# A change to a kernel

A Trainium2 kernel in raw Bass. Each change is traced through the code before it is run; then its result is given, and at the end why.

## The inputs

From the reference program:

~~~python
D_MODEL = 1024
BATCH = 1
SEQ = 1024
DEPTH = 1
GRID_W = 64
CTX_LEN = 256
EPS = 1e-6
HY_WIDTH = D_MODEL // 2
HY_ORDER = 2
SHORT_CONV = 3
FILT_BANDS = 8
FILT_EMB = 1 + 2 * FILT_BANDS
FILT_HIDDEN = 64
DECAY_TARGET = 1e-2
FAST_DECAY_PCT = 0.3
SLOW_DECAY_PCT = 1.5
NA_HEADS = 8
NA_HEAD_DIM = 64
NA_WIDTH = NA_HEADS * NA_HEAD_DIM
NA_WIN_H = 8
NA_WIN_W = 16
NA_COL_BLOCK = 16
NA_COL_BAND = 32
N_EXPERTS = 16
EC_CAPACITY = 2
D_FF_EXPERT = 2816
COL_Q = 3 * HY_WIDTH
COL_K = COL_Q + NA_WIDTH
COL_V = COL_K + NA_WIDTH
COL_G_HY = COL_V + NA_WIDTH
COL_G_NA = COL_G_HY + D_MODEL
P_IN = COL_G_NA + D_MODEL
kernel_name = 'hybrid_hyena_natten_ec_dit_block'
~~~

The reference program's inputs, by name, type and shape:

~~~text
x: float32 [1, 1024, 1024]
c: float32 [1, 1024]
ctx: float32 [1, 256, 1024]
c_ctx: float32 [1024]
w_mod: float32 [1, 1024, 6144]
b_mod: float32 [1, 6144]
norm1_g: float32 [1, 1024]
norm2_g: float32 [1, 1024]
w_in: float32 [1, 1024, 5120]
b_in: float32 [1, 5120]
hy_short_w: float32 [1, 3, 1536]
hy_short_b: float32 [1, 1536]
hy_skip: float32 [1, 2, 512]
filt_w1: float32 [1, 17, 64]
filt_b1: float32 [1, 64]
filt_w2: float32 [1, 64, 64]
filt_b2: float32 [1, 64]
filt_w3: float32 [1, 64, 2048]
filt_freq: float32 [1, 64]
na_rpb: float32 [1, 8, 15, 31]
w_branch_hy: float32 [1, 512, 1024]
w_branch_na: float32 [1, 512, 1024]
w_out: float32 [1, 1024, 1024]
w_router: float32 [1, 1024, 16]
w_gate: float32 [1, 16, 1024, 2816]
w_up: float32 [1, 16, 1024, 2816]
w_down: float32 [1, 16, 2816, 1024]
final_g: float32 [1024]
~~~

## The kernel

This version passes the check below. Parts that the changes do not touch are left out, as marked.

~~~python
import math
from contextlib import ExitStack
import numpy as np
import concourse.bass as bass
from concourse import mybir
F32 = mybir.dt.float32
F32R = mybir.dt.float32r
U32 = mybir.dt.uint32
ALU = mybir.AluOpType
ACT = mybir.ActivationFunctionType
AX_X = mybir.AxisListType.X
P = 128
T = 1024
D = 1024
CTX = 256
W = T + CTX
KD = D // P
TT = T // P
NT = W // P
EPS = 1e-6
HY = 512
HEADS, HD = 8, 64
GRID_W = 64
ROWS = T // GRID_W
WIN_H, WIN_W = 8, 16
E_N, CAP, FF = 16, 128, 2816
# ... lines 27 to 34 left out
MOD_CHUNKS = 6 * D // 512
MOD_EARLY = 2 * D // 512
# ... lines 37 to 41 left out
class Tally:
    def __init__(self, eng, step):
        self.eng, self.sem, self.done, self.turn = eng, step.sem, step.done, 0
# ... lines 45 to 49 left out
    def wait(self, but=0):
        self.eng.wait_ge(self.sem, self.turn + self.done - but)
    def then_wait(self, ins):
        self.inc(ins)
        self.wait()
    def enter(self, i, per):
        self.start, self.per = self.done, per
        self.turn = i * per
    def leave(self, turns):
        assert self.done - self.start == self.per, (self.done - self.start, self.per)
        self.done, self.turn = self.start + turns * self.per, 0
        self.step.done = self.done
# ... lines 62 to 64 left out
class Maker:
    def __init__(self, nc, ctx, phase=""):
        self.nc, self.ctx, self.phase = nc, ctx, phase
    def sb(self, name, shape, dt=F32, side="left"):
        return self.ctx.enter_context(self.nc.sbuf_tensor(self.phase + name, shape, dt, side=side))
    def psum(self, name, shape):
        return self.ctx.enter_context(self.nc.psum_tensor(self.phase + name, shape, F32))
    def sem(self, name):
        return self.ctx.enter_context(self.nc.semaphore(name))
def inverse_root(dve, dt, act_sqrt, var, root, inv, tmp):
    act_sqrt()
    dt.then_wait(dve.reciprocal(inv, root))
    dt.then_wait(dve.tensor_tensor(tmp, var, inv, ALU.mult))
    dt.then_wait(dve.tensor_tensor(tmp, tmp, inv, ALU.mult))
    dt.then_wait(dve.tensor_scalar(tmp, tmp, -0.5, 1.5, ALU.mult, ALU.add))
    dt.then_wait(dve.tensor_tensor(inv, inv, tmp, ALU.mult))
SEG_HY, SEG_Q, SEG_K, SEG_V, SEG_G = (0, 6), (6, 2), (8, 2), (10, 2), (12, 8)
N_UNITS = 12
N_BLOCKS = 2 * D // P
QUARTER = 256
BANKS = 7
LATE = MOD_CHUNKS - MOD_EARLY
PIECES = 4
def norm_and_project(nc, sems, a, keep, values):
    h_hi, h_lo, par, ident, c_silu = keep["h_hi"], keep["h_lo"], keep["par"], keep["ident"], keep["c_silu"]
    NC = MOD_EARLY
    with ExitStack() as ctx:
        m = Maker(nc, ctx, "proj_")
# ... lines 93 to 98 left out
        with ExitStack() as first:
            f = Maker(nc, first, "norm_")
            arg, turns = (f.sb(n, [FC, T]) for n in ("arg", "turns"))
            mod_rows_sb = f.sb("mod_row", [2, NC, 512])
# ... lines 103 to 108 left out
            par_rows = f.sb("par_rows", [N_PAR, P])
            c_col = f.sb("c_col", [P, 2, KD])
            ss, var, root, inv, tmp = (f.sb(n, [P, NT]) for n in ("ss", "var", "root", "inv", "tmp"))
            f.sb("room", [P, 2112])
            w_early = f.sb("w_mod", [P, PIECES, 2, 512])
            x_raw = f.sb("x_raw", [P, NT, D], side="right")
            ps_early = f.psum("ps_mod", [P, 2, 512])
# ... lines 116 to 132 stand in the diff
        x_in = [sems(f"x_in{n}") for n in range(3)]
        mlp_ps, mlp_arg, mlp_sin = (sems(n) for n in ("mlp_ps", "mlp_arg", "mlp_sin"))
        silu_ready, piece_used = sems("silu_ready"), sems("w_mod_piece_used")
        turned_in, stats_done = sems("columns_turned"), sems("stats_done")
        xn_ready, xt_done, full_ready, lo_done = (
            sems(n) for n in ("xn_ready", "xt_done", "full_ready", "h_lo_done"))
        cols_ready, var_ready = sems("cols_ready"), sems("var_ready")
        hi_ready, lo_ready, z_done, evacuated, conv_ready = (
            sems(n) for n in ("w_hi_ready", "w_lo_ready", "z_done", "evacuated", "conv_ready"))
# ... lines 142 to 146 left out
        g_hi_ready, g_lo_ready, g_kept = (sems(n) for n in ("g_hi_ready", "g_lo_ready", "g_kept"))
        b_mod_in, mod_used, mod_out = (sems(n) for n in ("b_late_in", "mod_used", "mod_out"))
# ... lines 149 to 153 left out
        V_AT = first_use[-1]
        BLOCKS_AT = 2
        def blocks(u):
            b = 2 * (u - BLOCKS_AT)
            return range(b, b + 2) if 0 <= b < N_BLOCKS else range(0)
        def chunk(u):
            return u - 1 if 1 <= u <= LATE else None
        def bank(u, c, th):
            return first_use[u] + (2 * th + c if u == 0 else 2 * c + th)
        with nc.Block() as block:
            @block.sync
            def _(sp):
# ... lines 166 to 178 left out
                def load_block(b):
                    if b < N_BLOCKS:
                        if b >= 2:
                            sp.wait_ge(g_lo_ready, b - 1)
                        sp.dma_start(g_raw[:, b % 2], g_src[SEG_G[0] * CH_UNIT + b]).then_inc(g_in[b % 2], 16)
# ... lines 184 to 187 left out
                def load_b_mod(n):
                    if n:
                        sp.wait_ge(mod_out, 16 * n)
                    sp.dma_start(mod_row[:], a["b_mod"].rearrange("(n o c) -> n o c", o=1, c=512)[NC + n]
# ... lines 192 to 194 left out
                sp.dma_start(ident[:], a["ident"]).then_inc(small_in, 16)
# ... lines 196 to 200 left out
                sp.dma_start(x_raw[:, TT:NT, :], ctx_src).then_inc(x_in[2], 16)
# ... lines 202 to 212 left out
                for u in range(SEG_V[0]):
                    load(u + 2)
                    if u == BLOCKS_AT - 1:
# ... lines 216 to 219 left out
                        sp.dma_start(bv_rows[:], bass.AP(a["b_in"].tensor, 5 * 512, [[0, P], [1, 512]])).then_inc(bv_in, 16)
                    n = chunk(u)
                    for c in range(CH_UNIT):
                        for b in blocks(u)[c:c + 1]:
                            load_block(b + 2)
                        if n is not None:
                            for q in (2 * c + 2, 2 * c + 3):
                                if PIECES * n + q < PIECES * LATE:
# ... lines 228 to 236 left out
            def _(pool):
                u_d = a["u_d"].rearrange("(c p) t -> c p t", p=P)
                qk_d = a["qk_d"].rearrange("(c p) t -> c p t", p=P)
                def keep_block(b):
                    pool.wait_ge(g_lo_ready, b + 1)
                    pool.dma_start(a["gw_d"][b], g_parts[:].bitcast(F32)).then_inc(g_kept, 16)
                def keep_mod(n):
                    pool.wait_ge(mod_row_ready, NC + n + 1)
                    pool.dma_start(a["mod_d"][0:1, (NC + n) * 512:(NC + n + 1) * 512], mod_row[:]
                                   ).then_inc(mod_out, 16)
                def keep_unit(u, c):
# ... lines 248 to 250 left out
                    elif u < SEG_V[0]:
                        cols = T if u < SEG_K[0] else W
                        pool.wait_ge(evacuated, first_use[u] + (2 * c + 2 if cols == T else 5))
# ... lines 254 to 264 left out
                pool.wait_ge(g_kept, 16 * N_BLOCKS)
                pool.wait_ge(mod_out, 16 * LATE)
            @block.tensor
            def _(pe):
# ... lines 269 to 272 left out
                def turn(n):
# ... lines 274 to 288 left out
                def bank_free(n):
                    if n >= BANKS:
                        pe.wait_ge(evacuated, n - BANKS + 1)
# ... lines 292 to 331 left out
                pe.transpose(ps_col[:, 0:N_PAR], par_rows[:], ident[0:N_PAR, 0:N_PAR]).then_inc(turned_in, 1)
# ... lines 333 to 354 left out
                pe.wait_ge(xn_ready, NT)
# ... lines 356 to 388 left out
            def _(act):
# ... lines 390 to 394 left out
                def split_block(b):
                    act.wait_ge(g_in[b % 2], 16 * (b // 2) + 16)
                    if b:
                        act.wait_ge(g_kept, 16 * b)
                    act.activation(g_parts[:, 0], g_raw[:, b % 2], ACT.Copy).then_inc(g_hi_ready, 1)
                def evacuate(n, out, bias, scale=1.0):
                    act.wait_ge(z_done, n + 1)
                    act.activation(out, ps[:, n % BANKS, :], ACT.Identity, bias=bias, scale=scale
                                   ).then_inc(evacuated, 1)
# ... lines 404 to 429 left out
                for t in range(NT):
# ... lines 431 to 434 left out
                    act.activation(h_full[:].rearrange("p a b -> p (a b)"), x_raw[:, t, :], ACT.Square,
                                   accum_out=ss[:, t:t + 1]).then_inc(stats_done, 1)
# ... lines 437 to 449 left out
                for u in range(1, SEG_V[0]):
# ... lines 451 to 453 left out
                    for c in range(CH_UNIT):
# ... lines 455 to 464 left out
                        else:
                            act.wait_ge(stored[c], 16 * u)
                            if u < SEG_K[0]:
                                x = ch - CH_UNIT * SEG_Q[0]
                                bias, scale = q_bias[:, x:x + 1], HD ** -0.5
                            else:
                                bias, scale = par[:, C_BIN + ch:C_BIN + ch + 1], 1.0
                            for th in range(2):
                                evacuate(bank(u, c, th), stage[:, c, th * 512:(th + 1) * 512], bias, scale)
                    if u >= SEG_K[0]:
# ... lines 475 to 480 left out
                        ins.then_inc(evacuated, 1)
                split(N_UNITS - 1)
            @block.vector
            def _(dve):
                dt = Tally(dve, keep["dve_step"])
                def sine_argument(layer):
# ... lines 487 to 493 left out
                    dt.then_wait(dve.tensor_scalar(turns[:], arg[:], 1.0 / (2.0 * math.pi), ROUND, ALU.mult, ALU.add))
                    dt.then_wait(dve.tensor_scalar(turns[:], turns[:], -ROUND, None, ALU.add))
                    dt.then_wait(dve.scalar_tensor_tensor(out=arg[:], in0=turns[:], scalar=-TWO_PI_HI, in1=arg[:],
                                                          op0=ALU.mult, op1=ALU.add))
                    dt.then_wait(dve.scalar_tensor_tensor(out=arg[:], in0=turns[:], scalar=-TWO_PI_LO, in1=arg[:],
                                                          op0=ALU.mult, op1=ALU.add))
                    dve.tensor_scalar(arg[:], arg[:], 3.1415925, -3.1415925, ALU.min, ALU.max).then_inc(mlp_arg, 1)
                def early_row(n):
                    dve.wait_ge(piece_used, PIECES * n + PIECES)
                    dve.tensor_tensor(mod_rows_sb[:, n, :], ps_early[0:2, n % 2, :], mod_rows_sb[:, n, :], ALU.add
# ... lines 504 to 507 left out
                def low(n):
                    k, g = fills[n]
                    t0, nt, _ = groups[g]
                    cols = slice(t0 * P, (t0 + nt) * P)
# ... lines 512 to 518 left out
                def split_block(b):
                    dve.wait_ge(g_hi_ready, b + 1)
                    dve.tensor_tensor(g_parts[:, 1], g_raw[:, b % 2], g_parts[:, 0].bitcast(F32), ALU.subtract
                                      ).then_inc(g_lo_ready, 1)
                def fold(n, q):
# ... lines 524 to 526 left out
                    for r in range(2):
                        k = 2 * q + r
                        by = c_silu[:, k, 0:1]
                        if k:
                            dt.wait()
                            ins = dve.scalar_tensor_tensor(out=folded[:, n % 2], in0=w_mod[:, q % 2, r, :], scalar=by,
                                                           in1=folded[:, n % 2], op0=ALU.mult, op1=ALU.add)
# ... lines 534 to 537 left out
                    dve.sem_inc(mod_used, 1)
                def add_b_mod(n):
                    dve.wait_ge(mod_done, n + 1)
                    dve.wait_ge(b_mod_in, 16 * n + 16)
                    dve.tensor_tensor(mod_row[:], ps_mod[0:1, :], mod_row[:], ALU.add).then_inc(mod_row_ready, 1)
                def convolve(u, c):
                    ch = CH_UNIT * u + c
                    def w(j):
                        at = C_SW + 12 * j + ch
                        return par[:, at:at + 1]
                    dve.wait_ge(evacuated, bank(u, c, 1) + 1)
                    if u:
                        dve.wait_ge(stored[c], 16 * u)
                    dt.then_wait(dve.tensor_scalar(conv[:, c], z_pad[:, c, 1:T + 1], w(1),
                                                   par[:, C_SB + ch:C_SB + ch + 1], ALU.mult, ALU.add))
                    dt.then_wait(dve.scalar_tensor_tensor(out=conv[:, c], in0=z_pad[:, c, 0:T], scalar=w(0),
                                                          in1=conv[:, c], op0=ALU.mult, op1=ALU.add))
                    dve.scalar_tensor_tensor(out=conv[:, c], in0=z_pad[:, c, 2:T + 2], scalar=w(2),
                                             in1=conv[:, c], op0=ALU.mult, op1=ALU.add).then_inc(conv_ready, 1)
# ... lines 557 to 559 left out
                for layer in range(2):
                    dt.then_wait(dve.tensor_tensor(mlp_col[:, 3 + layer:4 + layer], mlp_col[:, 0:1],
                                                   mlp_col[:, 1 + layer:2 + layer], ALU.mult))
                sine_argument(0)
                dve.wait_ge(stats_done, NT)
                dve.tensor_scalar(var[:], ss[:], 1.0 / D, EPS, ALU.mult, ALU.add).then_inc(var_ready, 1)
                inverse_root(dve, dt, lambda: dve.wait_ge(stats_done, NT + 1), var[:], root[:], inv[:], tmp[:])
# ... lines 567 to 571 left out
                for t in range(4, NT):
# ... lines 573 to 575 left out
                dve.tensor_scalar(q_bias[:], par[:, C_BIN + 12:C_BIN + 16], HD ** -0.5, None, ALU.mult
# ... lines 577 to 584 left out
                for j in range(2):
                    ins = dve.scalar_tensor_tensor(out=scale_col[:, j, :], in0=col[:, 1, j, :], scalar=1.0,
                                                   in1=par[:, C_NORM1:C_BIN], op0=ALU.add, op1=ALU.mult)
# ... lines 588 to 598 left out
                for u in range(1, SEG_V[0]):
# ... lines 600 to 606 left out
                                low(x)
                        if u < SEG_Q[0]:
                            convolve(u, c)
                        if n is not None:
                            fold(n, 2 * c)
                            fold(n, 2 * c + 1)
                    if chunk(u - 1) is not None:
# ... lines 614 to 623 stand in the diff
    return rs[0], rs[1] + WIN_H - rs[0]
T_ROWS = 14
T_MIN = -6
HALF = P // 2
CTX0 = 5 * P
def attend(nc, sems, a, keep, v_tok):
    ident = keep["ident"]
    with ExitStack() as ctx:
        m = Maker(nc, ctx, "attn_")
        q_raw = m.sb("q_raw", [P, 2, T])
        k_raw = m.sb("k_raw", [P, 2, W])
        q_two = m.sb("q_two", [P, 2, T], F32R)
        k_hi, k_lo = m.sb("k_hi", [P, 2, W], F32R), m.sb("k_lo", [P, 2, W], F32R)
        t_raw = m.sb("t_raw", [P, 2, T_ROWS, GRID_W])
        table = m.sb("table", [P, 2, T_ROWS, GRID_W])
        edged = m.sb("edged", [P, 2, WIN_H + 1, GRID_W])
        mask = m.sb("mask", [P, GRID_W])
        score = m.sb("score", [P, 2, (WIN_H + 1) * GRID_W])
# ... lines 642 to 649 stand in the diff
        ps_o = m.psum("ps_o", [P, 2, 512])
        qk_in, t_in = ([sems(f"{n}{s}") for s in range(2)] for n in ("qk_in", "t_in"))
        mask_in = sems("mask_in")
        q_high, k_high, q_split, k_split, tables, scored, max_ready, exps, turned = (
            sems(n) for n in ("q_high", "k_high", "q_split", "k_split", "tables", "scored", "max_ready", "exps", "turned"))
# ... lines 655 to 665 stand in the diff
            if n % 2:
                out.append((4, r0 // 2 + 4))
            return out
        with nc.Block() as block:
            @block.sync
            def _(sp):
                qk = a["qk_d"].rearrange("(w g p) t -> w g p t", w=2, p=HD)
                sp.dma_start(mask[:], a["na_mask"]).then_inc(mask_in, 16)
                rpb = a["rpb"]
                for g in range(HEADS):
                    hh = g % 2
# ... lines 677 to 679 left out
                    for half in range(2):
                        rows = slice(half * HALF, (half + 1) * HALF)
                        sp.dma_start(q_raw[rows, hh], qk[0, g][:, 0:T]).then_inc(qk_in[hh], 16)
                        sp.dma_start(k_raw[rows, hh], qk[1, g]).then_inc(qk_in[hh], 16)
                    if g >= 2:
                        sp.wait_ge(tables, g - 1)
                    for half in range(2):
                        src = bass.AP(rpb.tensor, (g * 15 + 1 - half) * P + 1, [[1, GRID_W], [P, T_ROWS], [1, GRID_W]])
                        sp.dma_start(t_raw[half * HALF:(half + 1) * HALF, hh], src).then_inc(t_in[hh], 16)
# ... lines 689 to 700 stand in the diff
            def _(pe):
                pe.sem_inc(scored, 1)
                pe.sem_inc(turned, 2)
                pe.sem_inc(filled, 2)
                def turn_probs(j, n):
                    pe.wait_ge(exps, UNITS * j + n + 3)
                    pe.wait_ge(copied, UNITS * j + n + 1)
                    for b, _ in blocks(n % TT) + [(5, 0), (6, 0)]:
                        mm = pe.transpose(ps_t[:, b // 4, (b % 4) * P:(b % 4 + 1) * P],
                                          prob[:, n % 2, b * P:(b + 1) * P], ident[:])
                    mm.then_inc(turned, 1)
                def scores(j, s):
                    i, hh = s % TT, s // TT
                    r0, rows = key_rows(i)
                    if i == 0:
                        pe.wait_ge(k_split, 4 * j + 2 * hh + 2)
                        pe.wait_ge(q_split, 2 * j + hh + 1)
                    cols = [(0, r0 * GRID_W, 512), (512, T, CTX)]
                    if rows > WIN_H:
                        cols = [(0, r0 * GRID_W, 512), (512, r0 * GRID_W + 512, GRID_W), (576, T, CTX)]
                    pe.wait_ge(exps, UNITS * j + s + 1)
                    for o, c, w in cols:
                        for x, k in enumerate((k_hi, k_lo)):
# ... lines 724 to 746 stand in the diff
                    elif s < 2 and before:
# ... lines 748 to 769 stand in the diff
                act.sem_inc(exps, 2)
                act.sem_inc(copied, 1)
                act.wait_ge(zeros, 1)
                def high(hh, which):
                    if which:
                        cols = slice((which - 1) * W // 2, which * W // 2)
                        act.activation(k_hi[:, hh, cols], k_raw[:, hh, cols], ACT.Copy).then_inc(k_high, 1)
                    else:
                        act.activation(q_two[:, hh], q_raw[:, hh], ACT.Copy).then_inc(q_high, 1)
                act.wait_ge(qk_in[0], 64)
                high(0, 0)
                high(0, 1)
                high(0, 2)
# ... lines 783 to 792 stand in the diff
                        "p (b q) -> p b q", q=P), ACT.Copy).then_inc(copied, 1)
                def exponentials(j, s):
                    n, w = s, key_rows(s % TT)[1] * GRID_W
# ... lines 796 to 812 stand in the diff
                    elif s < 2 and before:
# ... lines 814 to 824 stand in the diff
            def _(dve):
                dt = Tally(dve, keep["dve_step"])
                dve.sem_inc(used, 2)
                dve.memset(prob[:, :, 9 * GRID_W:CTX0], 0.0).then_inc(zeros, 1)
                dve.memset(keep["w3"][FC:P, :], 0.0)
                dve.memset(keep["h2"][FC:P, :], 0.0)
                dve.memset(edged[0:HALF, :, WIN_H], NEG)
                dve.memset(edged[HALF:P, :, 0], NEG)
                dve.wait_ge(mask_in, 16)
                def low_q(turn, hh):
                    dve.wait_ge(q_high, 2 * turn + hh + 1)
                    dve.tensor_tensor(q_two[HALF:P, hh], q_raw[HALF:P, hh], q_two[HALF:P, hh].bitcast(F32),
                                      ALU.subtract).then_inc(q_split, 1)
                def low_k(turn, hh, half):
                    cols = slice(half * W // 2, (half + 1) * W // 2)
                    dve.wait_ge(k_high, 4 * turn + 2 * hh + half + 1)
                    dve.tensor_tensor(k_lo[:, hh, cols], k_raw[:, hh, cols], k_hi[:, hh, cols].bitcast(F32),
                                      ALU.subtract).then_inc(k_split, 1)
                def make_table(turn, hh):
                    dve.wait_ge(t_in[hh], 32 * turn + 32)
                    dt.then_wait(dve.tensor_tensor(table[:, hh], t_raw[:, hh, :, ::-1], mask[:].unsqueeze(1).broadcast_to(
                        [P, T_ROWS, GRID_W]), ALU.add))
                    for part, first in ((slice(0, HALF), 0), (slice(HALF, P), 1)):
                        src = table[part, hh, first - WIN_H // 2 - T_MIN:first + WIN_H // 2 - T_MIN]
                        dt.inc(dve.tensor_scalar(edged[part, hh, first:first + WIN_H], src, 1.0, None, ALU.mult))
                    dt.wait()
                    dve.sem_inc(tables, 1)
# ... lines 852 to 855 left out
                def maxima(j, s):
                    n, i, hh = s, s % TT, s // TT
                    r0, rows = key_rows(i)
                    w = rows * GRID_W
                    first = r0 - 2 * i - T_MIN
                    bias = edged[:, hh] if rows > WIN_H else table[:, hh, first:first + WIN_H]
                    dve.wait_ge(scored, UNITS * j + n + 2)
                    dt.inc(dve.reduce_max(top[:, n % 2, 1:2], ps_s[:, n % 2, w:w + CTX], AX_X))
                    dt.then_wait(dve.tensor_tensor_reduce(score[:, n % 2, 0:w], ps_s[:, n % 2, 0:w],
                                                         bias.rearrange("p r c -> p (r c)"), 1.0, -3.0e38,
# ... lines 866 to 889 stand in the diff
                            elif s % TT == 5:
# ... lines 891 to 913 stand in the diff
HALF_C = HY // 2
PASSES = 4
def hyena(nc, sems, a, keep, y_t):
    par, ident = keep["par"], keep["ident"]
    with ExitStack() as ctx:
        m = Maker(nc, ctx, "hyena_")
        h2, w3, dft, idft, consts_in = (keep[n] for n in ("h2", "w3", "dft", "idft", "hyena_in"))
# ... lines 921 to 929 left out
        g_parts = m.sb("g_parts", [P, 2, 2, KD, P], F32R)
# ... lines 931 to 939 left out
        g_kept = [sems(f"g_out_kept{s}") for s in range(2)]
# ... lines 941 to 945 left out
        for q in range(PASSES):
            for i in range(NB):
                a_order += [("seg", q, i, pl) for pl in range(4)]
                if i % 2 == 0:
                    a_order += [("turn", q, i), ("turn", q, i + 1)]
# ... lines 951 to 953 left out
        N_G = N_BLOCKS * T // QUARTER
        WINDOW, INPUT, OUTPUT = range(3)
        first = {n: 1 for n in range(NB * (PASSES - 1))}
        second = {n: 1 for n in range(-NB, NB * (PASSES - 1))} | {NB * (PASSES - 1) + i: 6 for i in range(NB)}
        third = {n: 1 for n in range(NB * (PASSES - 1))}
        spread = [(n, k) for n in range(-NB, NB * PASSES) for k, share in enumerate((first, second, third))
# ... lines 960 to 964 left out
        with nc.Block() as block:
            @block.sync
            def _(sp):
# ... lines 968 to 984 left out
                def keep_g(n):
                    sp.wait_ge(g_evacuated, n + 1)
                    sp.dma_start(g_d[n // N_BLOCKS, n % N_BLOCKS], g_out[:, n % 2]).then_inc(g_kept[n % 2], 16)
# ... lines 988 to 997 left out
                for s in range(2):
                    sp.wait_ge(g_kept[s], 16 * N_G // 2)
            @block.gpsimd
            def _(pool):
                for n in range(N_G):
                    if n >= 2:
                        pool.wait_ge(g_done, n - 1)
                    pool.dma_start(g_parts[:, n % 2], a["gw_d"][n % N_BLOCKS]).then_inc(g_in[n % 2], 16)
                    if n % N_BLOCKS == 0:
                        if n:
                            pool.wait_ge(g_done, n)
                        pool.dma_start(h_parts[:], a["hq_d"][n // N_BLOCKS]).then_inc(h_in, 16)
            @block.tensor
            def _(pe):
# ... lines 1012 to 1017 left out
                def taps(q, i):
                    o, h = split(q)
                    for s in range(2):
# ... lines 1021 to 1023 left out
                        for d in range(2):
                            at = (2 * d + o) * HY + h * HALF_C
# ... lines 1026 to 1029 left out
                def gates(n):
                    pe.wait_ge(g_in[n % 2], 16 * (n // 2) + 16)
                    if n % N_BLOCKS == 0:
                        pe.wait_ge(h_in, 16 * (n // N_BLOCKS) + 16)
# ... lines 1034 to 1041 left out
                for p in range(-1, PASSES):
                    q = p + 1
                    for i in range(NB):
# ... lines 1045 to 1071 left out
                        if q < PASSES:
                            pe.wait_ge(a_used, a_at["turn", q, i // 2 * 2 + 1] + 1)
# ... lines 1074 to 1093 left out
            def _(act):
# ... lines 1095 to 1108 left out
                def gates(n):
                    b = C_BIN + SEG_G[0] * CH_UNIT + n % N_BLOCKS
                    act.wait_ge(g_done, n + 1)
                    if n >= 2:
                        act.wait_ge(g_kept[n % 2], 16 * (n // 2))
                    act.activation(g_out[:, n % 2], ps_g[:, n % 2, 0:QUARTER], ACT.Sigmoid, bias=par[:, b:b + 1]
                                   ).then_inc(g_evacuated, 1)
                for p in range(-1, PASSES):
                    for i in range(NB):
                        at = [n for n, what in enumerate(a_order) if what[1] == p + 1
# ... lines 1119 to 1133 left out
            def _(dve):
                dt = Tally(dve, keep["dve_step"])
                def decayed(q, i):
                    dve.wait_ge(decay_in[i % 2], 16 * (NB // 2 * q + i // 2 + 1))
                    if NB * q + i >= 2:
                        before = NB * q + i - 2
                        dve.wait_ge(a_done, a_at["seg", before // NB, before % NB, 3] + 1)
                    for s in range(2):
                        dve.wait_ge(tap_done, 2 * (NB * q + i) + s + 1)
                        ins = dve.tensor_tensor(
                            seg[:, i % 2, s], ps_tap[:, s, :].rearrange("p (d c) -> p d c", d=2),
                            decay[:, i % 2, s, :].unsqueeze(1).broadcast_to([P, 2, HALF_C]), ALU.mult)
                        if i == 0 and s == 0:
                            dt.then_wait(ins)
                            ins = dve.memset(seg[0:1, 0, 0, 1, :], 0.0)
                        ins.then_inc(tap_used, 1)
                def products(p, i):
# ... lines 1151 to 1175 left out
                    dve.sem_inc(y_ready, 1)
# ... lines 1177 to 1212 left out
def merge(nc, sems, a, keep, y_t, m_t):
    with ExitStack() as ctx:
        m = Maker(nc, ctx, "merge_")
        in_hi, in_lo = m.sb("in_hi", [P, 2, 4, T], F32R), m.sb("in_lo", [P, 2, 4, T], F32R)
        na_t = m.sb("na_t", [P, 4, T])
# ... lines 1218 to 1221 left out
        ps = m.psum("ps", [P, 4, 2, 512])
# ... lines 1223 to 1227 left out
        with nc.Block() as block:
            @block.sync
            def _(sp):
# ... lines 1231 to 1234 left out
                for k in range(4):
                    sp.dma_start(na_t[:, k], a["na_d"][k]).then_inc(na_in, 16)
# ... lines 1237 to 1246 left out
            def _(pe):
                pe.sem_inc(branched, 4)
# ... lines 1249 to 1281 left out
            def _(dve):
                dt = Tally(dve, keep["dve_step"])
                dve.sem_inc(bl_ready, 2)
                dve.sem_inc(merged, 4)
# ... lines 1286 to 1316 left out
def project_out(nc, sems, a, keep, m_t, logits):
    ident = keep["ident"]
    with ExitStack() as ctx:
# ... lines 1320 to 1331 left out
        ps_o = m.psum("ps_o", [P, 2, D])
# ... lines 1333 to 1341 left out
        with nc.Block() as block:
            @block.sync
            def _(sp):
# ... lines 1345 to 1348 left out
                for dst, at in ((g1_row, 2 * D), (shift_row, 3 * D), (scale_row, 4 * D)):
                    sp.dma_start(dst[:], bass.AP(mod.tensor, at, [[0, P], [1, D]])).then_inc(rows_in, 16)
                sp.dma_start(gain_row[:], bass.AP(a["norm2_g"].tensor, 0, [[0, P], [1, D]])).then_inc(rows_in, 16)
                sp.dma_start(router[:], a["w_router"].rearrange("(k p) e -> p k e", p=P)).then_inc(rows_in, 16)
                x_t, acc_t, h2_t_d = (a[n].rearrange("(t p) d -> t p d", p=P) for n in ("x", "acc_d", "h2_d"))
                sp.sem_inc(stored[0], 32)
                sp.sem_inc(stored[1], 32)
# ... lines 1356 to 1374 left out
            def _(pe):
                pe.sem_inc(projected, 2)
                pe.sem_inc(turned, 2)
                pe.sem_inc(routed, 2)
# ... lines 1379 to 1390 left out
                def turn(t, s):
# ... lines 1392 to 1416 left out
            def _(act):
                act.sem_inc(copied, 1)
                act.sem_inc(x1_ready, 2)
# ... lines 1420 to 1435 left out
            def _(dve):
                dt = Tally(dve, keep["dve_step"])
                dve.sem_inc(m_split, 2)
                dve.sem_inc(normed, 2)
                def split(t, s):
                    src = m_t[:, :, bass.ds(t * P, P)] if not isinstance(t, int) else m_t[:, :, t * P:(t + 1) * P]
                    dve.wait_ge(projected, t + 1)
                    dt.then_wait(dve.tensor_scalar(m_hi[:, s], src, 1.0, None, ALU.mult))
                    dve.tensor_tensor(m_lo[:, s], src, m_hi[:, s].bitcast(F32), ALU.subtract).then_inc(m_split, 1)
                def residual(t, s, i):
                    dve.wait_ge(projected, t + 3)
                    dve.wait_ge(stored[s], 32 * i + 32)
                    dt.then_wait(dve.tensor_tensor(x1[:, s], ps_o[:, s], g1_row[:], ALU.mult))
                    dve.wait_ge(xt_in[s], 16 * i + 16)
                    dve.tensor_tensor(x1[:, s], x1[:, s], x_in[:, s], ALU.add).then_inc(x1_ready, 1)
                    dve.wait_ge(squared, t + 1)
                    st = [stat[:, s, x:x + 1] for x in range(5)]
                    dve.tensor_scalar(st[1], st[0], 1.0 / D, EPS, ALU.mult, ALU.add).then_inc(var_ready, 1)
                    inverse_root(dve, dt, lambda: dve.wait_ge(rooted, t + 1), st[1], st[2], st[3], st[4])
                    dve.wait_ge(turned, t + 1)
                    dt.then_wait(dve.scalar_tensor_tensor(out=h2[:, s], in0=x1[:, s], scalar=st[3], in1=scale_row[:],
# ... lines 1457 to 1476 left out
CHUNKS = [(c, min(512, FF - c)) for c in range(0, FF, 512)]
UNITS = []
# ... lines 1479 to 1490 left out
def units_laid_out(w_gate, w_up, w_down):
# ... lines 1492 to 1495 left out
    for u, (name, c, q, parts) in enumerate(UNITS):
        at, w = CHUNKS[c]
# ... lines 1498 to 1508 left out
def choose(nc, sems, a, keep, logits, raw, raw_in, gate_col, idx_col):
    ident = keep["ident"]
    with ExitStack() as ctx:
        m = Maker(nc, ctx, "choose_")
        lg = logits[:, 0:TT * E_N].rearrange("p (t e) -> p t e", e=E_N)
        top, total, inv = (m.sb(n, [P, TT]) for n in ("top", "total", "inv"))
# ... lines 1515 to 1522 left out
        ahead, gap = m.sb("ahead", [P, E_N]), m.sb("gap", [P, E_N])
# ... lines 1524 to 1527 left out
        with nc.Block() as block:
# ... lines 1529 to 1547 left out
            def _(dve):
# ... lines 1549 to 1573 left out
                first, second = (lists[:, x, x * E_N:(x + 1) * E_N] for x in (0, 1))
# ... lines 1575 to 1583 left out
def experts(nc, sems, a, keep, raw, raw_in, gate_col, idx_col, out):
    ident = keep["ident"]
    with ExitStack() as ctx:
# ... lines 1587 to 1603 left out
        hi_ready, lo_ready, used, silu_done, multiplied, turned_h, h_high, h_parts = (
# ... lines 1605 to 1646 left out
        with nc.Block() as block:
# ... lines 1648 to 1685 left out
            def _(pe):
                def turn_x(e, half):
# ... lines 1688 to 1691 left out
                    for k in range(4):
                        at = (4 * half + k) * P
# ... lines 1694 to 1702 left out
                def unit(e, u):
# ... lines 1704 to 1720 left out
                    else:
                        ps = (ps_gate if name == "gate" else ps_up)[:, c % 2, 0:w]
# ... lines 1723 to 1801 left out
            def _(dve):
# ... lines 1803 to 1864 left out
                def add(t):
# ... lines 1866 to 1888 left out
def program(nc, a, out):
    with ExitStack() as ctx:
# ... lines 1891 to 1896 left out
        keep = {"ident": m.sb("identity", [P, P]), "par": m.sb("par", [P, N_PAR]),
                "c_silu": m.sb("c_silu", [P, KD, 2]), "dve_step": Steps(sems("dve_step")), "kept": sems("kept")}
        with ExitStack() as mixer:
            with ExitStack() as values:
                with ExitStack() as projection:
# ... lines 1902 to 1906 left out
                    v_tok = norm_and_project(nc, sems, a, keep, values)
# ... lines 1908 to 1930 left out
def laid_out(inputs):
# ... lines 1932 to 1955 left out
    turn = np.arange(BLK)[:, None, None] * (f[None] + 0.5) * (2.0 * math.pi / (2 * BLK))
# ... lines 1957 to 1975 left out
~~~

## The check

Each version is built for the chip and then run in the instruction-level simulator with its race detector on. The run must end, and the outputs must be finite and agree with the reference within bounds. A version can fail by a data race, a semaphore race, a deadlock, NaN or inf, wrong values, a read of memory that it has not written, or a refusal by the build. The simulator fills memory that was never written with NaN and refuses most reads of bytes that still belong to an earlier tile.

## Change 1, to the kernel above

~~~diff
--- before.py
+++ after.py
@@ -116,17 +116,19 @@
             f.psum("ps_room", [P, 2, 512])
             ps_x = f.psum("ps_x", [P, 3, 512])
             ps_col = f.psum("ps_col", [P, 512])
-        v_tok = Maker(nc, values).sb("v_tok", [P, NT, 512], side="right")
+        with ExitStack() as second:
+            f = Maker(nc, second, "proj_")
+            g_raw = f.sb("g_raw", [P, 2, KD, P], side="right")
+            g_parts = f.sb("g_parts", [P, 2, KD, P], F32R, side="right")
+            mod_row = f.sb("mod_row", [1, 512], side="right")
+        v_tok = Maker(nc, values).sb("v_tok", [P, NT, HEADS // 2, 3, HD], side="right")
         w_lo = m.sb("w_lo", [P, 2, KD, UNIT], F32R)
         folded = m.sb("folded", [P, 2, 512])
         stage = m.sb("stage", [P, 2, W])
         w_mod = m.sb("w_mod", [P, 2, 2, 512])
         z_pad = m.sb("z_pad", [P, 2, T + 2])
         conv = m.sb("conv", [P, 2, T])
-        g_raw = m.sb("g_raw", [P, 2, KD, P], side="right")
-        g_parts = m.sb("g_parts", [P, 2, KD, P], F32R, side="right")
         bv_rows = m.sb("bv_rows", [P, 512], side="right")
-        mod_row = m.sb("mod_row", [1, 512], side="right")
         ps = m.psum("ps", [P, BANKS, 512])
         ps_mod = m.psum("ps_mod", [P, 512])
         small_in, SMALL = sems("small_in"), 16 * 14
@@ -614,10 +616,15 @@
                         add_b_mod(chunk(u - 1))
                 split(N_UNITS - 1)
                 dve.wait_ge(bv_in, 16)
+                dve.wait_ge(g_kept, 16 * N_BLOCKS)
+                dve.wait_ge(mod_out, 16 * LATE)
+                dve.memset(v_tok[:, :, :, 1, :], 1.0)
                 for t in range(NT):
                     dve.wait_ge(z_done, V_AT + t + 1)
-                    dve.tensor_tensor(v_tok[:, t, :], ps[:, (V_AT + t) % BANKS, :], bv_rows[:], ALU.add
-                                      ).then_inc(evacuated, 1)
+                    by_pair = "p (j h d) -> p j h d"
+                    dve.tensor_tensor(v_tok[:, t, :, 0:3:2, :],
+                                      ps[:, (V_AT + t) % BANKS, :].rearrange(by_pair, j=HEADS // 2, h=2),
+                                      bv_rows[:].rearrange(by_pair, j=HEADS // 2, h=2), ALU.add).then_inc(evacuated, 1)
     return v_tok
 def key_rows(i):
     rs = [min(max(r - WIN_H // 2, 0), ROWS - WIN_H) for r in (2 * i, 2 * i + 1)]
@@ -642,8 +649,7 @@
         prob = m.sb("prob", [P, 2, CTX0 + CTX])
         prob_t = m.sb("prob_t", [P, 2, 7, P])
         top = m.sb("top", [P, 2, 3])
-        sums = m.sb("sums", [P, 4, 4])
-        na = m.sb("na", [P, TT, P])
+        inverse = m.sb("inverse", [P, 2, P])
         na_t = m.sb("na_t", [P, 4, T])
         ps_s = m.psum("ps_s", [P, 2, 1024])
         ps_t = m.psum("ps_t", [P, 2, 512])
@@ -655,11 +661,6 @@
         copied, filled, used, zeros = (
             sems(n) for n in ("probs_copied", "filled", "used", "zeros"))
         PAIRS, UNITS = HEADS // 2, 2 * TT
-        FILLS = UNITS + TT
-        def f_unit(n):
-            return n + max(n - TT - 2, 0)
-        def f_turn(i):
-            return min(UNITS, i + TT + 3) + i
         def blocks(i):
             r0, n = key_rows(i)
             out = [(b, r0 // 2 + b) for b in range(n // 2)]
@@ -689,12 +690,8 @@
                 for dst, name in ((keep["h2"][0:FC, :], "hidden_d"), (keep["w3"][0:FC, :], "filt_w3"),
                                   (keep["dft"][:], "dft"), (keep["idft"][:], "idft")):
                     sp.dma_start(dst, a[name]).then_inc(keep["hyena_in"], 16)
-                sp.wait_ge(qk_in[0], 64 * PAIRS)
-                sp.wait_ge(t_in[0], 32 * PAIRS)
-                sp.sem_inc(qk_in[0], 64)
-                sp.sem_inc(t_in[0], 32)
                 for j in range(PAIRS):
-                    sp.wait_ge(used, FILLS * (j + 1) + 2)
+                    sp.wait_ge(used, UNITS * (j + 1) + 2)
                     sp.dma_start(a["na_d"][j], na_t[:, j, :]).then_inc(keep["kept"], 16)
                 sp.wait_ge(keep["kept"], KEPT_NA)
             @block.tensor
@@ -724,23 +721,16 @@
                             mm = pe.matmul(ps_s[:, s % 2, o:o + w], q_two[:, hh, i * P:(i + 1) * P],
                                            k[:, hh, c:c + w], start=(x == 0), stop=(x == 1))
                     mm.then_inc(scored, 1)
-                def head_cols(tile, j, hh):
-                    at = j * P + hh * HD
-                    return v_tok[:, tile, at:at + HD] if isinstance(at, int) else v_tok[:, tile, bass.ds(at, HD)]
+                def head_and_ones(tile, j, hh):
+                    return v_tok[:, tile, j, hh:hh + 2, :].rearrange("p x d -> p (x d)")
                 def product(j, n):
                     pe.wait_ge(copied, UNITS * j + n + 2)
-                    f = f_unit(n)
-                    pe.wait_ge(used, FILLS * j + f + 1)
+                    pe.wait_ge(used, UNITS * j + n + 1)
                     todo = blocks(n % TT) + [(5, TT), (6, TT + 1)]
                     for x, (b, tile) in enumerate(todo):
-                        mm = pe.matmul(ps_o[:, f % 2, 0:HD], prob_t[:, n % 2, b, :],
-                                       head_cols(tile, j, n // TT),
+                        mm = pe.matmul(ps_o[:, n % 2, 0:P], head_and_ones(tile, j, n // TT), prob_t[:, n % 2, b, :],
                                        start=(x == 0), stop=(x == len(todo) - 1))
                     mm.then_inc(filled, 1)
-                def turn_out(j, i):
-                    f = f_turn(i)
-                    pe.wait_ge(used, FILLS * j + max(f_unit(TT + i) + 3, f + 1))
-                    pe.transpose(ps_o[:, f % 2, 0:P], na[:, i, :], ident[:]).then_inc(filled, 1)
                 def at_step(j, s, now, before):
                     if s >= 2 and now:
                         turn_probs(j, s - 2)
@@ -748,22 +738,14 @@
                         turn_probs(j - 1, UNITS + s - 2)
                     if now:
                         scores(j, s)
-                    if s == 3 and before:
-                        turn_out(j - 1, TT - 2)
-                        turn_out(j - 1, TT - 1)
                     if s >= 3 and now:
                         product(j, s - 3)
                     elif s < 3 and before:
                         product(j - 1, UNITS + s - 3)
-                        turn_out(j - 1, TT + s - 5)
-                    if s >= TT + 5 and now:
-                        turn_out(j, s - TT - 5)
-                for s in range(UNITS):
-                    at_step(0, s, True, False)
-                with pe.Fori(1, PAIRS) as j:
+                for j in range(PAIRS):
                     for s in range(UNITS):
-                        at_step(j, s, True, True)
-                for s in range(4):
+                        at_step(j, s, True, j > 0)
+                for s in range(3):
                     at_step(PAIRS, s, False, True)
             @block.scalar
             def _(act):
@@ -783,10 +765,8 @@
                 def copy_probs(j, n):
                     lo = 4 if key_rows(n % TT)[1] > WIN_H else 5
                     act.wait_ge(turned, UNITS * j + n + 3)
-                    if n >= 2:
-                        act.wait_ge(filled, FILLS * j + f_unit(n - 2) + 3)
-                    elif not (isinstance(j, int) and j == 0):
-                        act.wait_ge(filled, FILLS * (j - 1) + f_unit(UNITS + n - 2) + 3)
+                    if UNITS * j + n >= 2:
+                        act.wait_ge(filled, UNITS * j + n + 1)
                     act.activation(prob_t[:, n % 2, 0:4, :], ps_t[:, 0, :].rearrange(
                         "p (b q) -> p b q", q=P), ACT.Copy)
                     act.activation(prob_t[:, n % 2, lo:7, :], ps_t[:, 1, (lo - 4) * P:3 * P].rearrange(
@@ -796,17 +776,18 @@
                     act.wait_ge(max_ready, UNITS * j + n + 1)
                     act.wait_ge(turned, UNITS * j + n + 1)
                     act.activation(prob[:, n % 2, 0:w], score[:, n % 2, 0:w], ACT.Exp,
-                                   bias=top[:, n % 2, 2:3], accum_out=sums[:, n % 4, 0:1])
+                                   bias=top[:, n % 2, 2:3])
                     act.activation(prob[:, n % 2, CTX0:CTX0 + CTX], ps_s[:, n % 2, w:w + CTX], ACT.Exp,
-                                   bias=top[:, n % 2, 2:3], accum_out=sums[:, n % 4, 1:2]).then_inc(exps, 1)
+                                   bias=top[:, n % 2, 2:3]).then_inc(exps, 1)
                 def at_step(j, s, now, before):
                     if now:
-                        if s in (1, TT + 1):
-                            nh = s // TT
+                        nh = s // TT
+                        ahead = j + nh < PAIRS
+                        if s in (1, TT + 1) and ahead:
                             act.wait_ge(qk_in[1 - nh], 64 * (j + nh) + 64)
                             act.wait_ge(scored, UNITS * j + TT * nh + 1)
                             high(1 - nh, 0)
-                        if s % TT in (2, 3):
+                        if s % TT in (2, 3) and ahead:
                             high(1 - s // TT, s % TT - 1)
                     if s >= 2 and now:
                         copy_probs(j, s - 2)
@@ -814,11 +795,9 @@
                         copy_probs(j - 1, UNITS + s - 2)
                     if now:
                         exponentials(j, s)
-                for s in range(UNITS):
-                    at_step(0, s, True, False)
-                with act.Fori(1, PAIRS) as j:
+                for j in range(PAIRS):
                     for s in range(UNITS):
-                        at_step(j, s, True, True)
+                        at_step(j, s, True, j > 0)
                 for s in range(2):
                     at_step(PAIRS, s, False, True)
             @block.vector
@@ -866,24 +845,19 @@
                                                          ALU.add, ALU.max, top[:, n % 2, 0:1]))
                     dve.tensor_scalar(top[:, n % 2, 2:3], top[:, n % 2, 0:1], top[:, n % 2, 1:2], -1.0,
                                       ALU.max, ALU.mult).then_inc(max_ready, 1)
-                def keep_out(j, i):
-                    f = f_turn(i)
-                    dve.wait_ge(filled, FILLS * j + f + 3)
-                    dve.tensor_scalar(na_t[:, j, i * P:(i + 1) * P], ps_o[:, f % 2, 0:P], 1.0, None,
+                def normalize(j, n):
+                    i, hh = n % TT, n // TT
+                    head, total = (slice(x * HD, (x + 1) * HD) for x in (hh, 1 - hh))
+                    dve.wait_ge(filled, UNITS * j + n + 3)
+                    if UNITS * j + n >= 2:
+                        dve.wait_ge(used, UNITS * j + n + 1)
+                    dt.then_wait(dve.reciprocal(inverse[head, n % 2], ps_o[total, n % 2, 0:P]))
+                    dve.tensor_tensor(na_t[head, j, i * P:(i + 1) * P], ps_o[head, n % 2, 0:P], inverse[head, n % 2],
                                       ALU.mult).then_inc(used, 1)
-                def normalize(j, n):
-                    i = n % TT
-                    f = f_unit(n)
-                    dt.then_wait(dve.tensor_tensor(sums[:, n % 4, 2:3], sums[:, n % 4, 0:1],
-                                                   sums[:, n % 4, 1:2], ALU.add))
-                    dt.then_wait(dve.reciprocal(sums[:, n % 4, 3:4], sums[:, n % 4, 2:3]))
-                    dve.wait_ge(filled, FILLS * j + f + 3)
-                    dve.tensor_scalar(na[:, i, n // TT * HD:(n // TT + 1) * HD], ps_o[:, f % 2, 0:HD],
-                                      sums[:, n % 4, 3:4], None, ALU.mult).then_inc(used, 1)
                 def at_step(j, s, now, before):
                     if now:
                         maxima(j, s)
-                        if 2 <= s % TT <= 5:
+                        if 2 <= s % TT <= 5 and j + s // TT < PAIRS:
                             at = (j + s // TT, 1 - s // TT)
                             if s % TT == 2:
                                 low_q(*at)
@@ -891,23 +865,14 @@
                                 make_table(*at)
                             else:
                                 low_k(*at, s % TT - 3)
-                    if s <= 3 and before:
-                        for i in [TT + s - 6] + [TT - 2, TT - 1] * (s == 3):
-                            keep_out(j - 1, i)
-                    if s >= TT + 6 and now:
-                        keep_out(j, s - TT - 6)
                     if s >= 3 and now:
                         normalize(j, s - 3)
                     elif s < 3 and before:
                         normalize(j - 1, UNITS + s - 3)
-                for s in range(UNITS):
-                    at_step(0, s, True, False)
-                with dve.Fori(0, PAIRS - 1) as turn:
-                    dt.enter(turn, 6 + 4 * UNITS)
+                for j in range(PAIRS):
                     for s in range(UNITS):
-                        at_step(turn + 1, s, True, True)
-                    dt.leave(PAIRS - 1)
-                for s in range(4):
+                        at_step(j, s, True, j > 0)
+                for s in range(3):
                     at_step(PAIRS, s, False, True)
 BLK = 256
 NB = T // BLK
~~~

### Trace

1. The hunks in order.
- Allocations: `g_raw`, `g_parts` and `mod_row` go into a stack `second` that closes. `v_tok` grows to `[P, NT, 4, 3, 64]` over the same right-side bytes, then `bv_rows` follows.
- V evacuation: two DVE waits, a memset of the middle plane, and a strided `tensor_tensor`.
- attend: `sums` and `na` go, `inverse [P, 2, P]` comes, and `FILLS`, `f_unit` and `f_turn` go.
- sync: the dummy increments of `qk_in[0]` and `t_in[0]` go; the `used` target changes.
- PE: `product` is flipped, `turn_out` goes, and the Fori is unrolled.
- ACT: the `filled` wait, no `accum_out`, and an `ahead` guard.
- DVE: `normalize` is rewritten, `keep_out` goes, and there is a guard on the next-head work.

2. Right-side bytes. `x_raw` is 10*4096 = 40960. Measured down from the top, `g_raw` takes 0 to 8192, `g_parts` to 16384, `mod_row` to 18432. `v_tok` is 10*768*4 = 30720 from the top, and `bv_rows` runs to 32768. `v_tok` covers all three buffers of `second`, which are used after their stack closes, so aliasing is intended and must be ordered by semaphores. The handles stay usable after exit: `x_raw` is used in the same way after `first` closes.

3. Is every use of `g_raw` and `g_parts` over before the memset? `dve.wait_ge(g_kept, 16 * N_BLOCKS)` needs 256. `keep_block(b)` waits `g_lo_ready` b+1 and adds 16 when its DMA has read `g_parts`. DVE's subtract gives `g_lo_ready` after waiting `g_hi_ready`, which ACT gives after reading `g_raw`. ACT waits `g_kept` 16*b before block b, so one store at a time fills the count. At 256 block 15 has been loaded, split and stored, and `load_block` stops at b < 16. That part is ordered.

4. `mod_row`: `mod_out` 16*LATE = 128. `keep_mod(n)` follows `mod_row_ready`, and the load of n waits `mod_out` 16*n, so again one is in flight at a time. The last `add_b_mod` is chunk 7 at u = 9, inside the DVE loop before the new waits. Stores have read `mod_row` when 128 is met.

5. Can the two waits deadlock? Pool itself ends with `g_kept` and `mod_out` at these same values, so all stores are issued. `keep_unit` before that waits `evacuated` only for u < 10, which ACT evacuates without the V tiles. DVE has done every `split_block`, fold and `add_b_mod` by then. PE may stall on banks while V waits, but the last mod matmul feeds `add_b_mod(7)`, already past. No cycle is seen in the printed lines.

6. Do the new places of `g_raw` meet live `x_raw`? `g_raw` now lies on tiles 8 and 9, `g_parts` on 6 and 7; before they were on tiles 1 to 4. The first loads are issued under `if u == BLOCKS_AT - 1`, and lines 202 to 212 and 216 to 219, with any wait on `xt_done`, are left out. What is printed: `pe.wait_ge(xn_ready, NT)` covers all ten tiles at once. `ps` banks 4 to 6 overlay `ps_x`, so the transposes into `ps_x` have to be over before unit 1 fills those banks. The old places also held tiles of `x_raw`. Nothing printed shows a hazard, and nothing printed closes it fully; it remains the open point of the first hunk.

7. V evacuation operands. Output `v_tok[:, t, :, 0:3:2, :]` is [128, 4, 2, 64] with steps 192, 128, 1. `ps` and `bv_rows` split 512 into j, h, d in the same order as the old `j * P + hh * HD`. There is one PSUM input and one SBUF input, both starting at partition 0. The memset fills plane 1 and the add fills planes 0 and 2, so every byte of `v_tok` is written. They are disjoint and need no wait between them. PE reads them in a later Block.

8. `product`. For hh = 0 planes 0:2 are V then ones: `ps_o` rows 0 to 63 hold the output, rows 64 to 127 the sum. For hh = 1 planes 1:3 put the sum in 0 to 63 and the output in 64 to 127. Stationary is 128 by 128, moving is `prob_t` with 128 queries, both F32, K = 128 keys. The output is one bank per slot and `start` is on the first of each group.
Is the sum right with nine rows? Block 4 takes prob columns 512 to 639, of which 576 to 639 are the memset zeros, so ones times zero adds nothing. With eight rows block 4 is not used. The sum equals the two dropped `accum_out` values.

9. Counts, with N = 16j + n.
- `product` waits `copied` N+2 (1 initial plus N+1 copies) and `used` N+1 (2 initial plus normalizes through N-2). N = 0 asks 1 and has 2; N = 2 asks 3, so normalize 0; N = 63 asks 64, so normalize 61. Slot N%2 is free each time.
- `copy_probs` from N = 2 waits `filled` N+1: 2 initial plus products through N-2. `prob_t` is free.
- `normalize` waits `filled` N+3, product N itself, and `used` N+1, the end of normalize N-2 before `inverse` is rewritten. DVE issued N-2 earlier, so its own wait can be met.
- sync waits `used` 16(j+1)+2: 18, 34, 50, 66. The final total is 2 + 64 = 66.

10. Loop ends. Within j, products 0 to 12 run at s = 3 to 15; 13 to 15 run at s = 0 to 2 of the next j, and after j = 3 in `range(3)`. PE turns and ACT copies 14 and 15 run at s = 0, 1. ACT's tail of 2 suffices. DVE matches with 3. At j = 0 `before` is False.

11. Guards. At j = 3, s = 9 ACT has j + nh = 4, so `high` is skipped there and at s = 10, 11. DVE skips `low_q`, both `low_k` and `make_table` at s = 10 to 13 by the same sum. PE's last demands are `k_split` 4*3+2+2 = 16 and `q_split` 8, which eight heads give. The dummy increments fed only the skipped ninth head, so their removal starves nobody.

12. `normalize` operands. `reciprocal(inverse[head], ps_o[total])` reads partitions 64 to 127 and writes 0 to 63, or the reverse. Is a shift legal? The Trainium skill's page on VectorE judges the start quadrant of inputs and of the output separately, and its hang rule concerns two SBUF inputs in different quadrants. Here the reciprocal has one PSUM input. The multiply has one PSUM and one SBUF input, both on `head`, and writes `head`. `dt.then_wait` orders `inverse` before its read. Only the written half of `inverse` is read.

13. PSUM conflicts: `ps_o` slots are two banks, as [P, 2, 512] F32 gives 2 KiB each. PE writes a slot only after `used`, given by the multiply that follows the awaited reciprocal. The skill's rule of keeping engines apart by bank holds.

14. `na_t[head, j, i * P:...]` has partition hh*64+d and query along the free side, the layout the removed transpose produced. Each j is stored after its sixteen normalizes; other j use other columns. `Tally` without `enter` keeps turn 0, as the projection phase uses it; its `inc` is left out.

15. Space in attend: +10240 for `v_tok`, -4096 -64 +1024, net +7104 bytes. The tiles printed total about 133 KB with `v_tok`; the shapes of `dft`, `idft` and others are left out, so the total cannot be formed. The projection's right side shrinks from 40960 to 32768.

16. Weighing. No certain fault is found. The open points are the loads of `g_raw` onto tiles 8 and 9 of `x_raw` (a possible race) and attend's space. The riskiest new access is the write of `v_tok` over `g_parts`, closed by `dve.wait_ge(g_kept, 16 * N_BLOCKS)` with its partner on `mod_out`. The forecast is a pass.

Verdict before the run: it passes the check (chance of passing: 76 in 100).

### Result

The version passed the check.

## Why change 1 passed

A near version failed with a data race:

~~~text
RaceCondition: Single-core race (core 0)
WRITE(attn_inverse) without proper synchronization with prior op READ(attn_inverse) which is DVE instruction #646, but this WRITE is only synchronized with DVE instructions through #645.
Prior Instruction I-5618 : DVE TensorTensor wait:S[dve_step]>=322 out=[dt.float32@attn_na_t_set+265728:[[4096, 64], [1, 128]]] in=[dt.float32@attn_ps_o_set+65536:[[1024, 64], [1, 128]], dt.float32@attn_inverse_set+8192:[[128, 64], [1, 128]]] op=AluOpType.mult  update:S[used]++1
[cut]
~~~

From that version to this one:

~~~diff
--- before.py
+++ after.py
@@ -650,5 +650,5 @@
         prob_t = m.sb("prob_t", [P, 2, 7, P])
         top = m.sb("top", [P, 2, 3])
-        inverse = m.sb("inverse", [P, P])
+        inverse = m.sb("inverse", [P, 2, P])
         na_t = m.sb("na_t", [P, 4, T])
         ps_s = m.psum("ps_s", [P, 2, 1024])
@@ -850,6 +850,8 @@
                     head, total = (slice(x * HD, (x + 1) * HD) for x in (hh, 1 - hh))
                     dve.wait_ge(filled, UNITS * j + n + 3)
-                    dt.then_wait(dve.reciprocal(inverse[head], ps_o[total, n % 2, 0:P]))
-                    dve.tensor_tensor(na_t[head, j, i * P:(i + 1) * P], ps_o[head, n % 2, 0:P], inverse[head],
+                    if UNITS * j + n >= 2:
+                        dve.wait_ge(used, UNITS * j + n + 1)
+                    dt.then_wait(dve.reciprocal(inverse[head, n % 2], ps_o[total, n % 2, 0:P]))
+                    dve.tensor_tensor(na_t[head, j, i * P:(i + 1) * P], ps_o[head, n % 2, 0:P], inverse[head, n % 2],
                                       ALU.mult).then_inc(used, 1)
                 def at_step(j, s, now, before):
~~~

The easiest place to break is the tail. `inverse` is written by a reciprocal and read by a multiply that raises `used`, not `dve_step`. In the loop, the next `maxima` waits on later DVE instructions, which likely covers that multiply. After s = 15, `at_step(PAIRS, s, False, True)` runs `normalize` with no `maxima` between.

The message fits there. `attn_na_t` offset 265728 is 64*4096 + 3*1024 + 4*128, so the reader, #646, is the multiply of j = 3, n = 12, the last normalize of the loop. The write is likely the reciprocal of n = 13, same half of the partitions. It was ordered only through #645, likely the reciprocal of n = 12; its `filled` wait reaches, through `product`, only n = 11.

Here `inverse[head, n % 2]` puts n = 13 (N = 61) in slot 1 and leaves n = 12 slot 0. Slot 1 was last read at N = 59, and `dve.wait_ge(used, UNITS * j + n + 1)` asks 62: 2 initial plus normalizes 0 to 59. `product` N already waits that value before `filled`, so the wait looks redundant beside the second slot; the slot alone was not run.

The rule is the message's: program order on DVE does not order this write after the earlier read. The Trainium skill's page on VectorE states the like for a read after a write on the same engine; it does not speak of a write after a read.

On a chip. No chip run of this version is shown, and a pass in the simulator leaves that open.

The trace in hindsight. The forecast was right. Step 9 decided it: `used` N+1 is "the end of normalize N-2 before `inverse` is rewritten", with N%2 slots; step 12 added `dt.then_wait` between reciprocal and multiply. Recounted: 256 and 128 for the stores, 66 for `used`, 16 and 8 for the splits, net +7104 bytes. Step 16 ranked the `v_tok` overlay above `inverse`, though the near run broke at `inverse`. Steps 5, 6, 14 and 15 rested partly on left-out lines. The pass settles, for the simulator, step 6's doubt about `g_raw` over `x_raw` tiles 8 and 9 and step 15's doubt about space.

To carry over. When a DVE scratch tile is rewritten each turn, check that a wait covers its last reader even in the drain trips, where the other work whose waits covered it has stopped; with two slots, count the semaphore for the turn two back.
